# A change to a kernel

A Trainium2 kernel in raw Bass. Each change is traced through the code before it is run; then its result is given, and at the end why.

## The inputs

From the reference program:

~~~python
D_MODEL = 2048
BATCH = 1
SEQ = 512
DEPTH = 2
N_MIXERS = 4
MIX_WIDTH = D_MODEL
GROUP_WIDTH = MIX_WIDTH // N_MIXERS
HEAD_DIM = 128
N_HEADS = GROUP_WIDTH // HEAD_DIM
GLA_DK = HEAD_DIM // 2
GLA_DV = HEAD_DIM
GLA_RANK = 16
GLA_GATE_NORM = 16.0
GLA_CHUNK = 64
SWA_KV_HEADS = N_HEADS // 2
SWA_WINDOW = 128
DIFF_DQK = HEAD_DIM // 2
DIFF_BLOCK = 128
GDN_CONV = 4
GDN_CHUNK = 64
NORM_EPS = 1e-6
PROJ_SIZES = (
    N_HEADS * GLA_DK, N_HEADS * GLA_DK, N_HEADS * GLA_DV, GLA_RANK, GROUP_WIDTH,
    N_HEADS * HEAD_DIM, SWA_KV_HEADS * HEAD_DIM, SWA_KV_HEADS * HEAD_DIM, GROUP_WIDTH,
    N_HEADS * 2 * DIFF_DQK, N_HEADS * 2 * DIFF_DQK, N_HEADS * HEAD_DIM, GROUP_WIDTH,
    3 * GROUP_WIDTH, N_HEADS, N_HEADS, GROUP_WIDTH,
)
PROJ_WIDTH = 7192
kernel_name = "hybrid_parallel_heads_gla_swa_diff_gdn"
_drawn_inputs = setup_inputs
def setup_inputs(seed: int = 0) -> dict:
    key = jax.random.key(seed)
    ks = jax.random.split(key, 20)
    f32 = jnp.float32
    nrm = lambda k, shape: jax.random.normal(k, shape, f32)
    dt = jnp.exp(jax.random.uniform(ks[17], (DEPTH, N_HEADS), f32) * (math.log(0.1) - math.log(0.001)) + math.log(0.001))
    return {
        'x': nrm(ks[0], (BATCH, SEQ, D_MODEL)),
        'norm_g': 1.0 + 0.02 * nrm(ks[1], (DEPTH, D_MODEL)),
        'w_in': nrm(ks[2], (DEPTH, D_MODEL, PROJ_WIDTH)) * D_MODEL ** -0.5,
        'w_out': nrm(ks[3], (DEPTH, MIX_WIDTH, D_MODEL)) * MIX_WIDTH ** -0.5,
        'gla_w_lr2': nrm(ks[4], (DEPTH, GLA_RANK, N_HEADS * GLA_DK)) * GLA_RANK ** -0.5,
        'gla_b_lr2': 0.1 * nrm(ks[5], (DEPTH, N_HEADS * GLA_DK)),
        'gla_norm_g': 1.0 + 0.02 * nrm(ks[6], (DEPTH, GLA_DV)),
        'swa_q_norm_g': 1.0 + 0.02 * nrm(ks[7], (DEPTH, HEAD_DIM)),
        'swa_k_norm_g': 1.0 + 0.02 * nrm(ks[8], (DEPTH, HEAD_DIM)),
        'swa_sinks': nrm(ks[9], (DEPTH, N_HEADS)),
        'diff_q_norm_g': 1.0 + 0.02 * nrm(ks[10], (DEPTH, DIFF_DQK)),
        'diff_k_norm_g': 1.0 + 0.02 * nrm(ks[11], (DEPTH, DIFF_DQK)),
        'diff_lambda': 0.1 * nrm(ks[12], (DEPTH, 4, DIFF_DQK)),
        'diff_subln_g': 1.0 + 0.02 * nrm(ks[13], (DEPTH, HEAD_DIM)),
        'gdn_conv_w': nrm(ks[14], (DEPTH, GDN_CONV, 3 * GROUP_WIDTH)) * GDN_CONV ** -0.5,
        'gdn_A_log': jnp.log(jax.random.uniform(ks[15], (DEPTH, N_HEADS), f32, 1.0, 16.0)),
        'gdn_dt_bias': dt + jnp.log(-jnp.expm1(-dt)),
        'gdn_norm_g': 1.0 + 0.02 * nrm(ks[16], (DEPTH, HEAD_DIM)),
    }
def setup_inputs(seed=0):
    import zlib
    import numpy as np
    out = dict(_drawn_inputs(seed))
    spreads = {}
    factors = {'gla_b_lr2': 3.2,
     'gla_norm_g': 6.782,
     'swa_q_norm_g': 8.0,
     'swa_k_norm_g': 8.0,
     'diff_q_norm_g': 8.0,
     'diff_k_norm_g': 8.0,
     'diff_lambda': 4.35,
     'diff_subln_g': 8.0,
     'gdn_norm_g': 7.168,
     'swa_sinks': 64.0}
    for name, (base, spread) in spreads.items():
        noise = np.random.default_rng([zlib.crc32(name.encode()), seed]).standard_normal(out[name].shape)
        drawn = base * np.exp(spread * noise) if base else spread * noise
        out[name] = __import__('jax').numpy.asarray(drawn.astype(out[name].dtype))
    for name, factor in factors.items():
        out[name] = (out[name] * factor).astype(out[name].dtype)
    return out
~~~

## The kernel

This version passes the check below. Parts that the changes do not touch are left out, as marked.

~~~python
import math
from contextlib import ExitStack
import concourse.bass as bass
import numpy as np
from concourse import mybir
F32 = mybir.dt.float32
F32R = mybir.dt.float32r
U8 = mybir.dt.uint8
ALU = mybir.AluOpType
ACT = mybir.ActivationFunctionType
AX = mybir.AxisListType
P = 128
# ... lines 13 to 16 left out
HEADS, HD, DK = 4, 128, 64
CH = 64
# ... lines 19 to 23 left out
OFF = dict(aq=0, av=512, alr=1024, az=1040, bq=1552, bkv=2064, bz=2576, cq=3088, ck=3600, cv=4112, cz=4624,
           dq=5136, dk=5648, dv=6160, dbeta=6672, da=6676, dz=6680)
# ... lines 26 to 38 left out
SLOT = dict(dq=4, dk=5, dv=8, dz=3, bz=4, az=5, aq=6, av=7, bq=11, bkv=9, cq=3, ck=11, cv=12, cz=5)
# ... lines 40 to 43 left out
CONV = dict(dq=10, dk=11, dv=12)
# ... lines 45 to 52 left out
BLK = 32
GAP = 9
class Steps:
    def __init__(self, sem, steps, before=0):
        self.sem, self.steps, self.before = sem, steps, before
# ... lines 58 to 71 left out
        out = [f"{a}{'.' if a else ''}{x}" for a in out for x in r]
    return [fmt + x for x in out] if fmt else out
T = range(TILES)
H = range(HEADS)
SUBST = range(BLK - 2, 0, -1)
TWOS = range(TILES // 2)
def gdn_pe():
    out = []
# ... lines 80 to 86 stand in the diff
def gdn_act():
    out = []
    for u in TWOS:
        a, b = 2 * u, 2 * u + 1
        out += [f"{t}.{x}" for t in (a, b) for x in "sqk ex lnk rk irk".split()]
# ... lines 92 to 98 stand in the diff
    out = ["0.kn", "1.kn"] + [f"{t}.dx{h}" for t in (0, 1) for h in H]
    for u in TWOS:
        a, b = 2 * u, 2 * u + 1
        out += [f"{a}.{x}" for x in "red ke nb ei".split()]
# ... lines 103 to 114 stand in the diff
        out += [f"{b}.{x}" for x in "rn0 rn1 rn2 rn qs".split()] + [f"{a}.redo", f"{a}.mo"] + ([f"{a+2}.kn"] if u + 1 < len(TWOS) else []) + [f"{b}.w"]
        out += [f"{a}.{x}" for x in y] + ([f"{b}.s{x}" for x in ("0", "1", "2", "")] if b < TILES - 1 else [])
        out += [f"{b}.o"] + ([f"{b+2}.dx{h}" for h in H] + [f"{b+2}.kn"] if u + 1 < len(TWOS) else [])
    return out + [f"{TILES-1}.{x}" for x in ["redo", "mo"] + y]
QUADS = range(P // BLK)
def gla_pe():
    out = []
# ... lines 122 to 124 left out
def gla_act():
    out = []
    for t in T:
        out += [f"{t}.{x}" for x in "abs e l eb enb gate".split()]
        out += [f"{m}.{x}" for m in ([t - 1] if t else []) + ([t] if t == TILES - 1 else []) for x in "sqo0 sqo1 lno ro".split()]
    return out
def gla_dve():
    out = []
    for t in T:
        out += [f"{t}.{x}" for x in "g gh gl qd ki".split() + [f"qk{r}{c}" for r in QUADS for c in QUADS]]
        out += [f"{t}.d{j}{c}" for j in range(2) for c in QUADS] + [f"{t}.at0", f"{t}.at1"]
        out += ([f"{t-1}.redo"] + [f"{t-1}.y{h}" for h in H] if t else [])
        out += [f"{t}.{x}" for x in ("u0 s00 s01 u1 s10 s11" if t < TILES - 1 else "u0 s00 s01").split()]
        out += [f"{t}.g3"]
    return out + [f"{TILES-1}.{x}" for x in "redo y0 y1 y2 y3".split()]
def swa_pe():
    out = []
    for t in T:
        out += ([f"{t-1}.pv"] if t else []) + [f"{t}.{x}" for x in "s0 s1 pt0 pt1".split()]
    return out + [f"{TILES-1}.pv"]
def swa_act():
    return [f"{t}.{x}" for t in T for x in ("gate p0 p1 p2 p3 es" if t else "gate p0 p1 p2 p3 es PT0").split()]
def swa_dve():
    out = []
    for t in T:
        out += [f"{t}.{x}" for x in ("b0 b1 b2 b3" if t == 0 else "b0 b1 b2 b3 cm").split()]
        out += [f"{t}.{x}" for x in "mx mxs nm es g3 den rd".split()]
        out += [f"{t}.{x}" for x in ("PT1 y0 y1 y2 y3" if t == 0 else "PTp PTo y0 y1 y2 y3").split()]
    return out
TURNED = "k0 k1".split()
NORM_ACT = "ck lnc rc".split()
# ... lines 156 to 191 left out
def hybrid_trunk(nc, x, wstream, wsmall, pcol, prow, wlr, cf, masks, out, rows, hops):
    ctx = ExitStack()
    with ctx:
# ... lines 195 to 198 left out
        slots = sb("slots", [P, SLOTS, TILES, GW])
# ... lines 200 to 232 left out
        def unit(n, k):
            return slot(n)[:, k].rearrange("p (h c) -> p h c", h=HEADS)
        gen = [general[:, i].rearrange("p (h c) -> p h c", h=HEADS) for i in range(2)]
        ident = cf_sb[:, 0:128]
        upto, after, upto_all, after_all = (cf_sb[:, 128 * i:128 * i + 128] for i in range(1, 5))
# ... lines 238 to 251 left out
        banks = ctx.enter_context(nc.psum_tensor("mix", [P, 4, GW], F32))
        mix = [banks[:, i] for i in range(4)]
        mh = [m.rearrange("p (h c) -> p h c", h=HEADS) for m in mix]
        U = dict(S=unit(8, 0), W=unit(8, 1), R=(unit(8, 3), unit(7, 3)), QS=(unit(8, 2), gen[1]),
                 KE=(unit(9, 0), unit(9, 1)), QK=(unit(9, 2), unit(9, 3)), NT=(unit(7, 0), unit(7, 1)),
                 EX=(unit(6, 0), unit(6, 1)), EI=(unit(6, 2), unit(6, 3)), TT=(unit(13, 0), unit(13, 1)))
        U["QN"] = U["EI"] + (gen[1], unit(9, 1))
        U["SQ"] = slot(13)[:, 2:4].rearrange("p a (h c) -> p (a h) c", h=HEADS)
        two_tt = slot(13)[:, 0:2].rearrange("p a (h c) -> p (a h) c", h=HEADS)
# ... lines 261 to 275 stand in the diff
                   redo=general[:, 0, 64 * i + 28:64 * i + 32], mo=general[:, 0, 64 * i + 32:64 * i + 36])
              for i in range(2)]
        s12 = slot(12).rearrange("p a b -> p (a b)")
        s13 = slot(13).rearrange("p a b -> p (a b)")
        V = dict(T0=s12[:, 128:384], G=s12[:, 384:640], EB=s12[:, 640:896],
                 ENB=s13[:, 512:768], EBT=s12[:, 0:128].rearrange("p (j q c) -> p j q c", j=2, q=2),
                 QD=s13[:, 0:256], KI=s13[:, 256:512],
                 GH=halves[:, 0:256], GL=halves[:, 256:512], UPTO=halves[:, 512:640],
                 QKT=(s12[:, 1536:2048], s12[:, 1024:1536]), GATE=unit(13, 3), SQO=gen[1], AT=gen[0],
# ... lines 285 to 287 left out
        W = dict(QT=slot(QT_SLOT), KT=s6[:, 0:1024].rearrange("p (g n) -> p g n", g=2), GATE=unit(6, 3),
# ... lines 289 to 294 left out
        Z = dict(S=((f10[0], f10[1]), (f10[2], f10[3])), WT=(unit(4, 0), unit(4, 1)), OS=unit(4, 2), SQO=unit(4, 3),
# ... lines 296 to 298 left out
                 GATE=unit(13, 0))
# ... lines 300 to 322 left out
        acc_ready, acc_free = sem("acc_ready"), sem("acc_free")
# ... lines 324 to 356 left out
        CONV_DVE = Steps(sem("conv_dve"), [x for c in ("dq", "dk", "dv") for b in range(5)
                                           for x in ([f"{c}{b}{s}" for s in ("t2", "t1", "t0")] if b < 4 else []) +
                                           ([f"{c}{b-1}mul"] if b else [])])
        CONV_ACT = Steps(sem("conv_act"), [x for c in ("dq", "dk", "dv")
                                           for x in [f"{c}{b}t3" for b in range(4)] + [f"{c}{b}" for b in range(4)]])
        D_PE = Steps(sem("gdn_pe"), gdn_pe())
        D_ACT = Steps(sem("gdn_act"), gdn_act())
        D_DVE = Steps(sem("gdn_dve"), gdn_dve())
# ... lines 365 to 460 left out
        def _(pe):
# ... lines 462 to 482 left out
            def project(l, q, kt0, kts, act_kt, turned=False, ahead=None, mixer=None, stages=1, skip=0,
                        spread=1.0, last_of=True):
                slots_n, given = int(spread * 2 * (kts - skip)), 0
                for k in range(kts):
# ... lines 487 to 494 left out
                    for b in range(4):
                        if k == 0:
                            pe.wait_ge(acc_free, acc_free_value(l, q, b))
                        c = slice(b * P, b * P + P)
# ... lines 499 to 515 left out
                assert not mixer or given == stages
                if mixer and last_of:
                    for _ in mixer:
                        pass
            def gdn(l):
                q, k, v = (slot(CONV[c]) for c in ("dq", "dk", "dv"))
                def quarters():
                    for x in range(2):
# ... lines 524 to 530 stand in the diff
                    last.then_inc(D_PE.sem, D_PE.one(step))
                def dve_at(step):
                    pe.wait_ge(D_DVE.sem, D_DVE.at(l, step))
                def act_at(step):
                    pe.wait_ge(D_ACT.sem, D_ACT.at(l, step))
                def products(t, bank, lhsT, rhs, step):
                    for h in H:
                        last = nc.tensor.matmul(mh[bank][:, h], lhsT[:, h], rhs[:, h], start=True, stop=True)
                    done(f"{t}.{step}", last)
                for u in TWOS:
                    a, b = 2 * u, 2 * u + 1
                    ka, qa, kb, qb = (s[:, :, t * P:t * P + P] for t in (a, b) for s in (k, q))
                    if u:
                        dve_at(f"{a-1}.o")
# ... lines 545 to 551 left out
                    products(a, 0, ka, qa, "kq")
                    products(b, 1, kb, qb, "kq")
                    yield
                    for _ in range(GAP):
                        yield
                    dve_at(f"u{u}.in{P // BLK - 1}")
                    plain()
                    for x, n, h, js, j, rs_, r, ns in quarters():
# ... lines 560 to 571 stand in the diff
                                                start=True, stop=True)
                    done(f"u{u}.q", last)
# ... lines 574 to 603 stand in the diff
                    dve_at(f"{a}.w")
                    products(a, 1, U["KE"][0], U["W"], "s")
                    products(a, 0, U["QK"][0], U["W"], "o")
                    yield
                    dve_at(f"{a}.s")
                    products(b, 2, kb, U["S"], "ks")
                    products(b, 3, qb, U["S"], "qs")
                    yield
                    dve_at(f"{a}.o")
                    dve_at(f"{b}.rn")
                    products(b, 0, U["TT"][1], U["R"][1], "tr")
                    yield
                    dve_at(f"{b}.w")
# ... lines 617 to 620 left out
            def gla(l, t):
# ... lines 622 to 624 left out
                else:
                    pe.wait_ge(D_DVE.sem, D_DVE.at(l, f"{TILES-1}.y3"))
                pe.wait_ge(wlr_in, l * 16 + 16)
                nc.tensor.matmul(mix[1][:, 0:256], smT[:, t * P:t * P + P], wlr_sb[:, :],
# ... lines 629 to 631 left out
                for part in ("GH", "GL"):
                    last = nc.tensor.matmul(mix[0][:, 0:256], V["UPTO"], V[part],
# ... lines 634 to 637 left out
                def from_state(t):
                    pe.wait_ge(A_DVE.sem, A_DVE.at(l, f"{t}.s11" if t < TILES - 1 else f"{t}.s01"))
                    for h in H:
                        b, p = slice(DK * (h % 2), DK * (h % 2) + DK), h // 2
                        for j in range(2):
                            r = slice(CH * j, CH * j + CH)
                            last = nc.tensor.matmul(mh[3 - h % 2][r, h ^ 1], V["QKT"][t % 2][b, P * p + CH * j:P * p + CH * j + CH],
# ... lines 645 to 668 left out
                if t:
                    pe.wait_ge(A_DVE.sem, A_DVE.at(l, f"{t-1}.y3"))
# ... lines 671 to 676 left out
            def swa(l, t):
# ... lines 678 to 693 left out
                else:
                    yield
                    pe.wait_ge(A_DVE.sem, A_DVE.at(l, f"{TILES-1}.y3"))
# ... lines 697 to 700 left out
                else:
                    pe.wait_ge(B_DVE.sem, B_DVE.at(l, f"{t-1}.y3"))
# ... lines 703 to 712 left out
                for i in range(2):
# ... lines 714 to 716 left out
                    last.then_inc(B_PE.sem, B_PE.one(f"{t}.pt{i}"))
# ... lines 718 to 721 left out
            def dif(l, t):
# ... lines 723 to 726 left out
                def long_scores(g):
# ... lines 728 to 731 left out
                    else:
                        pe.wait_ge(B_DVE.sem, B_DVE.at(l, f"{TILES-1}.y3"))
# ... lines 734 to 761 left out
                        last = nc.tensor.transpose(mh[2][:, h], Z["S"][h // 2][0][:, 256 * (h % 2):256 * (h % 2) + P],
                                                   ident)
# ... lines 764 to 810 left out
            def turn_y(l):
                pe.wait_ge(C_DVE.sem, C_DVE.at(l, "0.y3"))
# ... lines 813 to 869 left out
        def _(act):
# ... lines 871 to 913 left out
            def w_hi_first(g):
# ... lines 915 to 918 left out
                for k in range(2):
                    if g == 0:
                        act.wait_ge((first_raw_in, raw_in[0])[k], 16)
                    nc.scalar.activation(w_hi[:, g % HI, k], w_raw[:, g % RAW, k], ACT.Copy).then_inc(hi_made, 1)
# ... lines 923 to 937 left out
            for l in range(DEPTH):
# ... lines 939 to 982 left out
                nc.scalar.activation(decs[:, :, :, :].rearrange("p a t h -> p (a t h)"), mix[3][:, 0:48], ACT.Exp) \
# ... lines 984 to 986 left out
                conv_gate("dv")
# ... lines 988 to 990 left out
                def out_scale(t):
                    mo = gs[t % 2]["mo"]
                    act.wait_ge(D_DVE.sem, D_DVE.at(l, f"{t}.mo"))
                    nc.scalar.activation(mo, mo, ACT.Ln).then_inc(D_ACT.sem, D_ACT.one(f"{t}.lno"))
                    act.wait_ge(D_ACT.sem, D_ACT.at(l, f"{t}.lno"))
                    nc.scalar.activation(mo, mo, ACT.Exp, scale=-0.5).then_inc(D_ACT.sem, D_ACT.one(f"{t}.ro"))
                def gdn():
                    w = lambda st, step: act.wait_ge(st.sem, st.at(l, step))
                    s = lambda step: (D_ACT.sem, D_ACT.one(step))
                    def natural(t):
                        G = gs[t % 2]
                        w(D_DVE, f"{t}.kn")
                        nc.scalar.activation(U["SQ"][:, 4:8], U["KE"][t % 2], ACT.Square).then_inc(*s(f"{t}.sqk"))
                        w(D_DVE, f"{t}.dx3")
                        nc.scalar.activation(U["EX"][t % 2], U["EX"][t % 2], ACT.Exp).then_inc(*s(f"{t}.ex"))
                        w(D_DVE, f"{t}.red")
                        nc.scalar.activation(G["lnk"], G["ss"][:, 4:8], ACT.Ln, bias=eps_t[:, :]) \
                            .then_inc(*s(f"{t}.lnk"))
                        w(D_ACT, f"{t}.lnk")
                        nc.scalar.activation(G["rk"], G["lnk"], ACT.Exp, scale=-1.0).then_inc(*s(f"{t}.rk"))
                        nc.scalar.activation(G["irk"], G["lnk"], ACT.Exp, scale=0.5).then_inc(*s(f"{t}.irk"))
                    def q_squares(t):
                        w(D_DVE, f"{t}.qn")
                        nc.scalar.activation(U["QN"][t], U["QN"][t], ACT.Square).then_inc(*s(f"{t}.sqq"))
                    for u in TWOS:
                        a, b = 2 * u, 2 * u + 1
                        natural(a)
                        yield
                        natural(b)
                        yield
                        for t in (a, b):
                            x = t % 2
                            w(D_DVE, f"{t}.nt3")
# ... lines 1024 to 1031 stand in the diff
                        yield
                        for i in range(GAP):
                            yield
                            if u == 0 and i < TILES:
                                if i == 0:
# ... lines 1037 to 1053 stand in the diff
                        w(D_DVE, f"{a}.o")
                        nc.scalar.activation(U["W"], U["QS"][0], ACT.Square).then_inc(*s(f"{a}.sqo"))
                        yield
                        yield
                        out_scale(a)
                        yield
                        w(D_DVE, f"{b}.o")
                        nc.scalar.activation(U["W"], U["QS"][1], ACT.Square).then_inc(*s(f"{b}.sqo"))
                        yield
                delta = gdn()
                for c, n in GDN_STAGES.items():
                    for _ in range(n - 1):
                        next(delta)
                    if c == "bz":
                        act.wait_ge(D_DVE.sem, D_DVE.at(l, f"{TILES-1}.g3"))
                    if c == "aq":
                        act.wait_ge(D_DVE.sem, D_DVE.at(l, f"{TILES-1}.qk"))
# ... lines 1071 to 1084 left out
                for t in T:
# ... lines 1086 to 1088 left out
                    nc.scalar.activation(V["T0"], mix[1][:, 0:256], ACT.Abs).then_inc(*s("abs"))
# ... lines 1090 to 1094 left out
                    nc.scalar.activation(V["EB"], mix[0][:, 0:256], ACT.Exp, scale=1.0 / 16).then_inc(*s("eb"))
                    nc.scalar.activation(V["ENB"], mix[0][:, 0:256], ACT.Exp, scale=-1.0 / 16).then_inc(*s("enb"))
# ... lines 1097 to 1100 left out
                    for m in ([t - 1] if t else []) + ([t] if t == TILES - 1 else []):
# ... lines 1102 to 1105 left out
                        for i in range(2):
                            nc.scalar.activation(V["SQO"][:, i::2], mh[3 - i][:, 1 - i::2], ACT.Square) \
                                .then_inc(A_ACT.sem, A_ACT.one(f"{m}.sqo{i}"))
                        act.wait_ge(A_DVE.sem, A_DVE.at(l, f"{m}.redo"))
                        nc.scalar.activation(sa, ss[:, 0:4], ACT.Ln, bias=eps_t[:, :], scale=1.0 / HD) \
                            .then_inc(A_ACT.sem, A_ACT.one(f"{m}.lno"))
                        act.wait_ge(A_ACT.sem, A_ACT.at(l, f"{m}.lno"))
                        nc.scalar.activation(sa, sa, ACT.Exp, scale=-0.5).then_inc(A_ACT.sem, A_ACT.one(f"{m}.ro"))
# ... lines 1114 to 1168 left out
                def hop_back(t):
                    act.wait_ge(hop_out, 32 * (TILES * l + t + 1))
                    for i, c in enumerate(("cq", "ck")):
                        for r in range(P // BLK):
                            to = (ws[:, :], slot(SLOT[c])[:, t])[i]
# ... lines 1174 to 1182 left out
                act.wait_ge(A_DVE.sem, A_DVE.at(l, f"{TILES-1}.y3"))
# ... lines 1184 to 1224 left out
                act.wait_ge(B_DVE.sem, B_DVE.at(l, f"{TILES-1}.y3"))
# ... lines 1226 to 1236 left out
                def dif_scale(t):
                    act.wait_ge(C_DVE.sem, C_DVE.at(l, f"{t}.redo"))
                    nc.scalar.activation(stat[:, 44:48], ss[:, 0:4], ACT.Ln, bias=eps_t[:, :], scale=1.0 / HD) \
                        .then_inc(C_ACT.sem, C_ACT.one(f"{t}.lno"))
                    act.wait_ge(C_ACT.sem, C_ACT.at(l, f"{t}.lno"))
                    nc.scalar.activation(stat[:, 44:48], stat[:, 44:48], ACT.Exp, scale=-0.5) \
                        .then_inc(C_ACT.sem, C_ACT.one(f"{t}.ro"))
                for t in back:
# ... lines 1245 to 1269 left out
                    if t == 0:
                        w(C_PE, "t")
                        nc.scalar.activation(Z["WTS"][:, 0:HEADS], mh[2], ACT.Copy).then_inc(*s("wT"))
# ... lines 1273 to 1281 left out
                    nc.scalar.activation(Z["SQO"], Z["OS"], ACT.Square).then_inc(*s("sqo"))
# ... lines 1283 to 1300 left out
        def _(dve):
# ... lines 1302 to 1356 left out
            def gate(St, l, t, Zs, tmp):
                dve.wait_ge({id(D_DVE): D_ACT, id(A_DVE): A_ACT, id(B_DVE): B_ACT, id(C_DVE): C_ACT}[id(St)].sem,
# ... lines 1359 to 1379 left out
            for l in range(DEPTH):
# ... lines 1381 to 1397 left out
                dve.tensor_tensor(smT[0:SMALL_ROWS, :], mix[0][0:SMALL_ROWS, :], rrow[0:SMALL_ROWS, :], ALU.mult).then_inc(*si("smT"))
# ... lines 1399 to 1424 left out
                def decayed(t):
                    for h in H:
                        dve.tensor_scalar(U["EX"][t % 2][:, h], unit(5, t)[:, h], glog[:, t, h:h + 1], 0.0,
                                          ALU.subtract, ALU.min).then_inc(D_DVE.sem, D_DVE.one(f"{t}.dx{h}"))
# ... lines 1429 to 1439 left out
                gw = lambda st, step: dve.wait_ge(st.sem, st.at(l, step))
                gi = lambda step: (D_DVE.sem, D_DVE.one(step))
                def turned_tile(c, t, dst, step):
                    src = slot(CONV[c])[:, :, t * P:t * P + P].rearrange("p h (r c) -> p h r c", c=BLK)
                    for r in range(P // BLK):
                        for f in range(P // BLK):
                            rs_, fs = slice(BLK * r, BLK * r + BLK), slice(BLK * f, BLK * f + BLK)
                            last = dve.transpose(dst[rs_, :, fs], src[fs, :, r])
                    last.then_inc(*gi(f"{t}.{step}"))
# ... lines 1449 to 1487 left out
                dve.memset(two_tt, 0.0).then_inc(*si("zero_tt"))
# ... lines 1489 to 1491 left out
                def gdn_mean(t):
                    G = gs[t % 2]
                    gw(D_ACT, f"{t}.sqo")
                    dve.reduce_sum(G["redo"], U["W"], AX.X).then_inc(*gi(f"{t}.redo"))
                    gw(D_DVE, f"{t}.redo")
                    dve.scalar_tensor_tensor(G["mo"], G["redo"], 1.0 / HD, G["cq"], ALU.mult, ALU.add) \
                        .then_inc(*gi(f"{t}.mo"))
                def gdn_out(t):
# ... lines 1500 to 1502 left out
                    for h in H:
                        dve.scalar_tensor_tensor(gz[:, h], U["QS"][t % 2][:, h], gs[t % 2]["mo"][:, h:h + 1], gz[:, h],
                                                 ALU.mult, ALU.mult).then_inc(*gi(f"{t}.y{h}"))
                def sums_of(t):
                    G, x = gs[t % 2], t % 2
                    gw(D_ACT, f"{t}.sqk")
                    dve.reduce_sum(G["ss"][:, 4:8], U["SQ"][:, 4:8], AX.X).then_inc(*gi(f"{t}.red"))
                    if t < TILES - 1:
                        gw(S_ACT, "decs")
                        dve.tensor_tensor(U["KE"][x], U["KE"][x], cols(decs[:, 1, t]), ALU.mult) \
                            .then_inc(*gi(f"{t}.ke"))
                def q_sums(t):
                    G = gs[t % 2]
                    gw(D_ACT, f"{t}.sqq")
                    dve.reduce_sum(G["ss"][:, 0:4], U["QN"][t], AX.X).then_inc(*gi(f"{t}.redq"))
                    gw(D_DVE, f"{t}.redq")
                    dve.tensor_scalar(G["cq"], G["ss"][:, 0:4], EPS, EPS * HD, ALU.add, ALU.mult) \
                        .then_inc(*gi(f"{t}.cq"))
                def gates_of(t):
                    G, x = gs[t % 2], t % 2
                    gw(D_ACT, f"{t}.irk")
                    dve.tensor_tensor(G["nb"], nbeta[:, t], G["rk"], ALU.mult).then_inc(*gi(f"{t}.nb"))
                    dve.tensor_tensor(U["EI"][x], U["EX"][x], heads(upto_all), ALU.mult).then_inc(*gi(f"{t}.ei"))
                def gram(t):
# ... lines 1527 to 1529 left out
                    for h in H:
                        dve.scalar_tensor_tensor(U["NT"][x][:, h], mh[2 + x][:, h], G["nb"][:, h:h + 1],
                                                 U["EX"][x][:, h], ALU.mult, ALU.mult).then_inc(*gi(f"{t}.nt{h}"))
                def masked(t):
                    gw(D_PE, f"{t}.kq")
                    gw(D_DVE, f"{t}.ei")
                    dve.tensor_tensor(U["QK"][t % 2], mh[t % 2], U["EI"][t % 2], ALU.mult).then_inc(*gi(f"{t}.qk"))
                def values_of(t):
                    R = U["R"][t % 2]
                    gw(D_DVE, f"{t}.vn")
                    dve.scalar_tensor_tensor(R, R, 1.0 if t else -1.0, cols(gs[t % 2]["irk"]),
                                             ALU.mult, ALU.mult).then_inc(*gi(f"{t}.r"))
                def old_state(t):
                    R = U["R"][t % 2]
                    gw(D_PE, f"{t}.ks")
                    gw(D_DVE, f"{t}.r")
                    for h in H:
                        dve.scalar_tensor_tensor(R[:, h], mh[2][:, h], decs[:, 0, t, h:h + 1], R[:, h],
                                                 ALU.mult, ALU.subtract).then_inc(*gi(f"{t}.{('rn0', 'rn1', 'rn2', 'rn')[h]}"))
                    gw(D_PE, f"{t}.qs")
                    dve.tensor_tensor(U["QS"][t % 2], mh[3], cols(decs[:, 0, t]), ALU.mult).then_inc(*gi(f"{t}.qs"))
                def new_values(t):
                    gw(D_PE, f"{t}.tr")
                    dve.tensor_tensor(U["W"], mh[0], cols(gs[t % 2]["nb"]), ALU.mult).then_inc(*gi(f"{t}.w"))
                def new_state(t):
                    gw(D_PE, f"{t}.s")
                    if t:
                        for h in H:
                            dve.scalar_tensor_tensor(U["S"][:, h], U["S"][:, h], decs[:, 2, t, h:h + 1], mh[1][:, h],
                                                     ALU.mult, ALU.add).then_inc(*gi(f"{t}.{('s0', 's1', 's2', 's')[h]}"))
                    else:
                        dve.tensor_copy(U["S"], mh[1]).then_inc(*gi(f"{t}.s"))
                def outputs(t):
                    gw(D_PE, f"{t}.o")
                    if t:
                        gw(D_DVE, f"{t}.qs")
                        dve.tensor_tensor(U["QS"][t % 2], mh[0], U["QS"][t % 2], ALU.add).then_inc(*gi(f"{t}.o"))
                    else:
                        dve.tensor_copy(U["QS"][0], mh[0]).then_inc(*gi(f"{t}.o"))
                def block_inverse(u):
                    gw(D_ACT, f"{2*u+1}.cut{P // BLK - 1}")
                    dve.tensor_tensor(N_blk, N_blk, after_blk.unsqueeze(1).broadcast_to([P, 8, BLK]), ALU.mult) \
                        .then_inc(*gi(f"u{u}.up"))
                    gw(D_DVE, f"u{u}.up")
                    dve.tensor_tensor(Y_blk, N_blk, diag_blk.unsqueeze(1).broadcast_to([P, 8, BLK]), ALU.add) \
                        .then_inc(*gi(f"u{u}.first"))
                    done = "first"
                    for i in SUBST:
                        n = BLK - 1 - i
                        gw(D_DVE, f"u{u}.{done}")
                        nc.vector.stream_shuffle(row_blk[:, :, 0:n], Y_blk[:, :, i + 1:], [i] * BLK) \
                            .then_inc(*gi(f"u{u}.row{i}"))
                        gw(D_DVE, f"u{u}.row{i}")
                        dve.tensor_tensor(part_blk[:, :, 0:n], row_blk[:, :, 0:n],
                                          N_blk[:, :, i:i + 1].broadcast_to([P, 8, n]), ALU.mult) \
                            .then_inc(*gi(f"u{u}.part{i}"))
                        gw(D_DVE, f"u{u}.part{i}")
                        dve.tensor_tensor(Y_blk[:, :, i + 1:], part_blk[:, :, 0:n], Y_blk[:, :, i + 1:], ALU.add) \
                            .then_inc(*gi(f"u{u}.sum{i}"))
                        done = f"sum{i}"
                    gw(D_DVE, f"u{u}.{done}")
                    for i in range(P // BLK):
                        r, c = slice(BLK * i, BLK * i + BLK), BLK * i % CH
                        dve.transpose(X2_cols[r, :, c:c + BLK], Y_blk[r]).then_inc(*gi(f"u{u}.in{i}"))
                gw(CONV_DVE, "dv3mul")
                for u in TWOS:
                    a, b = 2 * u, 2 * u + 1
                    sums_of(a)
                    gates_of(a)
                    if u:
                        gdn_mean(a - 1)
                    sums_of(b)
                    dve.memset(X2_cols, 0.0).then_inc(*gi(f"u{u}.xi"))
                    gates_of(b)
                    gram(a)
# ... lines 1605 to 1610 stand in the diff
                    if u:
                        gdn_out(a - 1)
# ... lines 1613 to 1629 stand in the diff
                        old_state(a)
                    new_values(a)
                    new_state(a)
                    outputs(a)
                    if u + 1 < len(TWOS):
                        decayed(a + 2)
                    q_sums(a)
# ... lines 1637 to 1639 left out
                    if u + 1 < len(TWOS):
                        turned_tile("dk", a + 2, U["KE"][0], "kn")
# ... lines 1642 to 1646 left out
                    if u + 1 < len(TWOS):
                        decayed(b + 2)
                        turned_tile("dk", b + 2, U["KE"][1], "kn")
                gdn_mean(TILES - 1)
                gdn_out(TILES - 1)
                dve.wait_ge(D_DVE.sem, D_DVE.at(l, f"{TILES-1}.y3"))
                dve.memset(V["S"][:, 0], 0.0).then_inc(A_DVE.sem, A_DVE.one("zero_s"))
                dve.memset(V["AT"], 0.0).then_inc(A_DVE.sem, A_DVE.one("zero_a"))
                dve.tensor_copy(V["UPTO"], upto).then_inc(A_DVE.sem, A_DVE.one("upto"))
                def swa_queries():
# ... lines 1657 to 1662 left out
                    for r in range(P // BLK):
                        for f in range(P // BLK):
                            rs_, fs = slice(BLK * r, BLK * r + BLK), slice(BLK * f, BLK * f + BLK)
# ... lines 1666 to 1694 left out
                def turn_bz(t, rows):
                    dve.wait_ge(B_DVE.sem, B_DVE.at(l, f"{t}.y3"))
# ... lines 1697 to 1716 left out
                def outputs(t):
                    gz = slot(SLOT["az"])[:, t].rearrange("p (h c) -> p h c", h=HEADS)
                    dve.wait_ge(A_ACT.sem, A_ACT.at(l, f"{t}.ro"))
# ... lines 1720 to 1723 left out
                for t in T:
# ... lines 1725 to 1742 left out
                    for r in QUADS:
                        for c in QUADS:
                            rows, cs = slice(BLK * r, BLK * r + BLK), slice(BLK * c, BLK * c + BLK)
                            dve.transpose(turned[cs, :, rows], both[rows, :, cs]).then_inc(*s(f"qk{r}{c}"))
# ... lines 1747 to 1761 left out
                    for j in range(2 if t < TILES - 1 else 1):
# ... lines 1763 to 1765 left out
                        dve.tensor_tensor(new, mh[j][:, 0:2], old, ALU.add).then_inc(*s(f"u{j}"))
# ... lines 1767 to 1818 left out
                for t in T:
# ... lines 1820 to 1858 left out
                    else:
                        dve.tensor_copy(W["PT"][:, 2:4, 0:P],
                                        mix[1][:, :].rearrange("p (h c) -> p h c", h=2)[:, :, 0:P]).then_inc(*s("PT1"))
# ... lines 1862 to 1873 left out
                def turn_cz(t):
                    dve.wait_ge(C_DVE.sem, C_DVE.at(l, f"{t}.y3"))
# ... lines 1876 to 1897 left out
                def dif_sum(t):
                    dve.wait_ge(C_ACT.sem, C_ACT.at(l, f"{t}.sqo"))
                    dve.reduce_sum(ss[:, 0:4], Z["SQO"], AX.X).then_inc(C_DVE.sem, C_DVE.one(f"{t}.redo"))
                def dif_out(t):
                    gz = slot(SLOT["cz"])[:, t].rearrange("p (h c) -> p h c", h=HEADS)
                    dve.wait_ge(C_ACT.sem, C_ACT.at(l, f"{t}.ro"))
# ... lines 1904 to 1907 left out
                for t in back:
# ... lines 1909 to 1916 left out
                                dve.scalar_tensor_tensor(Z["S"][g][m][:, 256 * i:256 * i + n],
                                                         dist[:, 384 - P * t:384 - P * t + n], -SLOPES_C[h],
                                                         mix[2 * g + m][:, 256 * i:256 * i + n], ALU.mult, ALU.add) \
# ... lines 1920 to 1934 left out
                            dve.scalar_tensor_tensor(Z["S"][g][0][:, c], Z["S"][g][1][:, c], stat[:, 24 + h:25 + h],
                                                     Z["S"][g][0][:, c], ALU.mult, ALU.add).then_inc(*s(f"w{h}"))
# ... lines 1937 to 2000 left out
                    dve.tensor_tensor(Z["OS"], mh[3], cols(stat[:, 16:24:2]), ALU.mult).then_inc(*s("os"))
# ... lines 2002 to 2092 left out
~~~

## The check

Each version is built for the chip and then run in the instruction-level simulator with its race detector on. The run must end, and the outputs must be finite and agree with the reference within bounds. A version can fail by a data race, a semaphore race, a deadlock, NaN or inf, wrong values, a read of memory that it has not written, or a refusal by the build. The simulator fills memory that was never written with NaN and refuses most reads of bytes that still belong to an earlier tile.

## Change 1, to the kernel above

~~~diff
--- before.py
+++ after.py
@@ -80,7 +80,7 @@
     for u in TWOS:
         a, b = 2 * u, 2 * u + 1
         out += [f"{a}.kk", f"{b}.kk", f"{a}.kq", f"{b}.kq"]
-        out += [f"u{u}.{x}" for x in ("y", "tx", "q", "fin")]
+        out += [f"u{u}.{x}" for x in ("y", "q", "fin")]
         out += ([f"{a}.ks", f"{a}.qs"] if u else []) + [f"u{u}.pt", f"{a}.tr", f"{a}.s", f"{a}.o", f"{b}.ks", f"{b}.qs"]
         out += [f"{b}.tr"] + ([f"{b}.s"] if b < TILES - 1 else []) + [f"{b}.o"]
     return out
@@ -92,7 +92,9 @@
         out += [f"{t}.cut{i}" for t in (a, b) for i in range(P // BLK)] + ([f"{t}.gate" for t in T] if u == 0 else [])
         if u:
             out += [f"{a-1}.lno", f"{a-1}.ro"]
-        out += [f"u{u}.y", f"u{u}.y7", f"u{u}.tt0", f"{a}.sqq", f"u{u}.tt2", f"{b}.sqq", f"{a}.sqo", f"{a}.lno", f"{a}.ro", f"{b}.sqo"]
+        out += [f"u{u}.xt{i}{r}" for i in range(P // BLK) for r in range(2)] + [f"u{u}.y"]
+        out += [f"u{u}.td{i}" for i in range(P // BLK)] + [f"u{u}.y70", f"u{u}.y71", f"{a}.sqq", f"u{u}.pt0", f"u{u}.pt1"]
+        out += [f"{b}.sqq", f"{a}.sqo", f"{a}.lno", f"{a}.ro", f"{b}.sqo"]
     return out + [f"{TILES-1}.lno", f"{TILES-1}.ro"]
 def gdn_dve():
     y = "y0 y1 y2 y3".split()
@@ -103,12 +105,12 @@
         if u:
             out += [f"{a-1}.redo", f"{a-1}.mo"]
         out += [f"{b}.red"] + ([f"{b}.ke"] if b < TILES - 1 else []) + [f"u{u}.xi", f"{b}.nb", f"{b}.ei"]
-        out += [f"{t}.nt{h}" for t in (a, b) for h in H] + [f"{a}.qk", f"{b}.qk", f"u{u}.up", f"u{u}.first"]
+        out += [f"{t}.nt{h}" for t in (a, b) for h in H] + [f"{a}.qk", f"{b}.qk", f"u{u}.xz", f"u{u}.up", f"u{u}.first"]
         out += [f"u{u}.{x}{i}" for i in SUBST for x in ("row", "part", "sum")]
         out += [f"u{u}.in{i}" for i in range(P // BLK)] + [f"{a}.vn", f"{a}.r"]
         out += [f"{a-1}.{x}" for x in y] if u else [f"{t}.g3" for t in T]
-        out += [f"u{u}.xt", f"{b}.vn", f"u{u}.x", f"{a}.qn"]
-        out += [f"u{u}.tt1", f"{b}.r", f"{b}.qn"] + ([f"{a}.{x}" for x in "rn0 rn1 rn2 rn qs".split()] if u else []) + [f"{a}.w"]
+        out += [f"{b}.vn", f"u{u}.x", f"u{u}.tb1", f"u{u}.tb3", f"{a}.qn"]
+        out += [f"{b}.r", f"{b}.qn"] + ([f"{a}.{x}" for x in "rn0 rn1 rn2 rn qs".split()] if u else []) + [f"{a}.w"]
         out += ([f"{a}.s{h}" for h in range(3)] if u else []) + [f"{a}.s", f"{a}.o"]
         out += [f"{a+2}.dx{h}" for h in H] if u + 1 < len(TWOS) else []
         out += [f"{t}.{x}" for t in (a, b) for x in ("redq", "cq")]
@@ -261,15 +263,15 @@
         X2 = slot(13)[:, 2].rearrange("p (n r c) -> p n r c", n=4, r=2)
         X2_by_r = slot(13)[:, 2].rearrange("p (n r c) -> p r n c", n=4, r=2)
         X2_cols = slot(13)[:, 2].rearrange("p (n c) -> p n c", n=8)
-        XT2 = unit(7, 2)
+        XT2 = U["EX"][0]
         N_blk, Y_blk = (slot(7)[:, 2, 8 * BLK * i:8 * BLK * (i + 1)].rearrange("p (n c) -> p n c", n=8) for i in range(2))
         row_blk, part_blk = (mix[2 + i][:, 0:8 * BLK].rearrange("p (n c) -> p n c", n=8) for i in range(2))
         Y2 = slot(13)[:, 3].rearrange("p (j c) -> p j c", j=2)
         Y7 = slot(7)[CH:P, 2].rearrange("p (n c) -> p n c", n=8)
         y_out = banks[:, 2:4, 0:256]
         p_out = banks[:, 2:4, 256:512]
-        end_fin = mix[0].rearrange("p (n c) -> p n c", n=8)
-        end_pt = mix[1].rearrange("p (n c) -> p n c", n=8)
+        end_y7 = mix[1][:, 0:256].rearrange("p (h c) -> p h c", h=HEADS)
+        end_pt = mix[1][:, 256:512].rearrange("p (h c) -> p h c", h=HEADS)
         gs = [dict(ss=general[:, 0, 64 * i:64 * i + 8], lnk=general[:, 0, 64 * i + 8:64 * i + 12],
                    rk=general[:, 0, 64 * i + 12:64 * i + 16], irk=general[:, 0, 64 * i + 16:64 * i + 20],
                    nb=general[:, 0, 64 * i + 20:64 * i + 24], cq=general[:, 0, 64 * i + 24:64 * i + 28],
@@ -524,7 +526,7 @@
                         for g in range(2):
                             for j in range(2):
                                 for r in range(2):
-                                    n = 2 * g + x
+                                    n = 2 * x + g
                                     yield (x, n, 2 * g + r, slice(CH * j, CH * j + CH), j, slice(CH * r, CH * r + CH), r,
                                            slice(CH * n, CH * n + CH))
                 def done(step, last):
@@ -560,12 +562,8 @@
                         last = nc.tensor.matmul(y_out[rs_, j, ns], U["NT"][x][js, h, js], X2[js, n, r],
                                                 start=True, stop=True)
                     done(f"u{u}.y", last)
-                    for n in range(4):
-                        last = nc.tensor.transpose(mh[1][:, n], X2[:, n].rearrange("p r c -> p (r c)"), ident)
-                    done(f"u{u}.tx", last)
                     yield
                     act_at(f"u{u}.y")
-                    dve_at(f"u{u}.xt")
                     plain()
                     for x, n, h, js, j, rs_, r, ns in quarters():
                         last = nc.tensor.matmul(p_out[js, r, ns], XT2[rs_, n, js], Y2[rs_, j, ns],
@@ -574,30 +572,25 @@
                     yield
                     dve_at(f"u{u}.x")
                     plain()
-                    for x in range(2):
-                        for h in H:
-                            n, r = 2 * (h // 2) + x, h % 2
-                            for j in range(2):
-                                js = slice(CH * j, CH * j + CH)
-                                nc.tensor.matmul(end_fin[js, 4 * x + h], X2[js, n, r], ident[js, js],
-                                                 start=True, stop=True)
-                            last = nc.tensor.matmul(end_pt[CH:P, 4 * x + h], U["NT"][x][0:CH, h, CH:P], X2[0:CH, n, r],
-                                                    start=True, stop=True)
+                    for h in H:
+                        for x in range(2):
+                            last = nc.tensor.matmul(end_y7[CH * x:CH * x + CH, h], U["NT"][x][0:CH, h, CH:P],
+                                                    X2_cols[0:CH, 4 * x + h], start=True, stop=True)
                     done(f"u{u}.fin", last)
                     if u:
                         products(a, 2, ka, U["S"], "ks")
                         products(a, 3, qa, U["S"], "qs")
                     yield
-                    act_at(f"u{u}.y7")
-                    dve_at(f"u{u}.tt1")
+                    act_at(f"u{u}.y71")
+                    dve_at(f"u{u}.tb3")
                     plain()
-                    for x in range(2):
-                        for h in H:
-                            last = nc.tensor.matmul(end_pt[0:CH, 4 * x + h], Y7[:, 4 * x + h],
+                    for h in H:
+                        for x in range(2):
+                            last = nc.tensor.matmul(end_pt[CH * x:CH * x + CH, h], Y7[:, 4 * x + h],
                                                     U["TT"][x][CH:P, h, CH:P], start=True, stop=True)
                     done(f"u{u}.pt", last)
                     yield
-                    act_at(f"u{u}.tt2")
+                    act_at(f"u{u}.pt1")
                     dve_at(f"{a}.rn" if u else f"{a}.r")
                     products(a, 0, U["TT"][0], U["R"][0], "tr")
                     yield
@@ -1024,8 +1017,7 @@
                             for i in range(P // BLK):
                                 r = slice(BLK * i, BLK * i + BLK)
                                 nc.scalar.activation(
-                                    N_blk[r].rearrange("p (g x r) c -> p g x r c", g=2, x=2)[:, :, x],
-                                    U["NT"][x][r, :, r].rearrange("p (g r) c -> p g r c", g=2), ACT.Copy) \
+                                    N_blk[r, 4 * x:4 * x + 4], U["NT"][x][r, :, r], ACT.Copy) \
                                     .then_inc(*s(f"{t}.cut{i}"))
                         if u:
                             out_scale(a - 1)
@@ -1037,17 +1029,31 @@
                                     act.wait_ge(acc_free, acc_free_after(l, CHUNKS.index("dz"), 3))
                                 nc.scalar.activation(slot(SLOT["bz"])[:, i], slot(SLOT["dz"])[:, i], ACT.Tanh) \
                                     .then_inc(*s(f"{i}.gate"))
+                        w(D_DVE, f"u{u}.sum{SUBST[-1]}")
+                        by_r = Y_blk.rearrange("p (n r) c -> p r n c", r=2)
+                        for i in range(P // BLK):
+                            for r in range(2):
+                                to = CH * r + BLK * (i % 2)
+                                nc.scalar.activation(XT2[to:to + BLK, :, BLK * i:BLK * i + BLK],
+                                                     by_r[BLK * i:BLK * i + BLK, r], ACT.Copy) \
+                                    .then_inc(*s(f"u{u}.xt{i}{r}"))
                         w(D_PE, f"u{u}.y")
                         nc.scalar.activation(Y2, y_out, ACT.Copy).then_inc(*s(f"u{u}.y"))
+                        for i in range(P // BLK):
+                            r = slice(BLK * i, BLK * i + BLK)
+                            nc.scalar.activation(two_tt[r, :, r], Y_blk[r], ACT.Copy).then_inc(*s(f"u{u}.td{i}"))
                         yield
                         yield
                         w(D_PE, f"u{u}.fin")
-                        nc.scalar.activation(Y7, end_pt[CH:P], ACT.Copy).then_inc(*s(f"u{u}.y7"))
-                        nc.scalar.activation(two_tt[0:CH, :, 0:CH], end_fin[0:CH], ACT.Copy).then_inc(*s(f"u{u}.tt0"))
+                        for x in range(2):
+                            nc.scalar.activation(Y7[:, 4 * x:4 * x + 4], end_y7[CH * x:CH * x + CH], ACT.Copy) \
+                                .then_inc(*s(f"u{u}.y7{x}"))
                         q_squares(a)
                         yield
                         w(D_PE, f"u{u}.pt")
-                        nc.scalar.activation(two_tt[0:CH, :, CH:P], end_pt[0:CH], ACT.Copy).then_inc(*s(f"u{u}.tt2"))
+                        for x in range(2):
+                            nc.scalar.activation(two_tt[0:CH, 4 * x:4 * x + 4, CH:P], end_pt[CH * x:CH * x + CH],
+                                                 ACT.Copy).then_inc(*s(f"u{u}.pt{x}"))
                         q_squares(b)
                         yield
                         yield
@@ -1605,6 +1611,8 @@
                     gram(b)
                     masked(a)
                     masked(b)
+                    gw(D_DVE, f"{b}.nt3")
+                    dve.memset(XT2, 0.0).then_inc(*gi(f"u{u}.xz"))
                     block_inverse(u)
                     turned_tile("dv", a, U["R"][0], "vn")
                     values_of(a)
@@ -1613,17 +1621,17 @@
                     else:
                         for t in T:
                             gate(D_DVE, l, t, slot(SLOT["dz"])[:, t], slot(SLOT["bz"])[:, t])
-                    gw(D_PE, f"u{u}.tx")
-                    dve.tensor_copy(XT2, mh[1]).then_inc(*gi(f"u{u}.xt"))
                     turned_tile("dv", b, U["R"][1], "vn")
                     gw(D_PE, f"u{u}.q")
                     plain()
                     dve.copy_predicated(X2_by_r, m_x[LEVELS - 1][:, 0:CH].unsqueeze(1).unsqueeze(1)
                                         .broadcast_to([P, 2, 4, CH]),
                                         p_out.rearrange("p r (n c) -> p r n c", n=4)).then_inc(*gi(f"u{u}.x"))
+                    gw(D_DVE, f"u{u}.x")
+                    for i in (1, 3):
+                        dve.transpose(two_tt[BLK * (i - 1):BLK * i, :, BLK * i:BLK * i + BLK],
+                                      X2_cols[BLK * i:BLK * i + BLK, :, 0:BLK]).then_inc(*gi(f"u{u}.tb{i}"))
                     turned_tile("dq", a, U["QN"][a], "qn")
-                    gw(D_PE, f"u{u}.fin")
-                    dve.tensor_copy(two_tt[CH:P, :, CH:P], end_fin[CH:P]).then_inc(*gi(f"u{u}.tt1"))
                     values_of(b)
                     turned_tile("dq", b, U["QN"][b], "qn")
                     if u:
~~~

### Trace

1. The diff, in order.
- `gdn_pe`: `tx` leaves.
- `gdn_act`: `xt{i}{r}`, `td{i}`, `y70`, `y71`, `pt0`, `pt1` enter. `y7`, `tt0`, `tt2` leave.
- `gdn_dve`: `xz`, `tb1`, `tb3` enter. `xt`, `tt1` leave.
- Buffers: `XT2` moves from `unit(7, 2)` to `U["EX"][0]`, which is `unit(6, 0)`. `end_fin` in bank 0 goes. `end_y7` and `end_pt` are the two halves of bank 1.
- `quarters`: `n = 2 * x + g`.
- PE: the `tx` transposes and the `end_fin` products go. `fin` and `pt` write 64-partition halves chosen by x.
- ACT: the cuts use index 4x+h, followed by `xt`, `td`, split `y7` and split `pt`.
- DVE: memset of `XT2`, and two sets of transposes into `two_tt`. The `xt` and `tt1` copies go.

2. Are the step lists in program order? ACT for u=0: cuts, gates, then `xt00 xt01 xt10 ... xt31`, `y`, `td0..td3`, `y70`, `y71`, `0.sqq`, `pt0`, `pt1`, `1.sqq`. For u=1, `1.lno` and `1.ro` precede `xt`, matching `out_scale(a - 1)` before the gap. DVE: `{a}.qk`, `{b}.qk`, `xz`, `up`, `first`, the substitution, `in0..in3`, `vn`, `r`, gates or `y`, `{b}.vn`, `x`, `tb1`, `tb3`, `{a}.qn`, `{b}.r`. The code follows these. PE emits `y`, `q`, `fin`. No remaining wait names `tx`, `xt`, `tt0`, `tt1`, `tt2` or bare `y7`.

3. Does the new n agree everywhere? `X2_cols` splits as 2n+r = 4x+2g+r = 4x+h. The cut writes `N_blk[r, 4 * x:4 * x + 4]` from `[32,4,32]`. For x=1, g=0, r=1 the index is 5, which is h=1 of tile b. `end_y7` reads `X2_cols[0:CH, 4 * x + h]`, and `two_tt` is ordered by 4x+h too. The indexing agrees.

4. Does `xt` rebuild the old transpose? `X2_cols[32i+k, n, c+j]` equals `Y_blk[32i+j, n, k]` with c = 32(i%2). The old `XT2[64r+c+j, n, 32i+k]` therefore equals `Y_blk[32i+j, 2n+r, k]`. The new write starts at `to = CH * r + BLK * (i % 2)`: 0 and 64 for i=0, 32 and 96 for i=3. Columns and values match. Other blocks need zero, which `dve.memset(XT2, 0.0)` supplies. ACT waits `sum1`, later than `xz`, and PE's `q` waits `act_at(f"u{u}.y")`, later than every `xt`. The contents are right if nobody else writes there.

5. Is `two_tt` complete? `td` writes the diagonal 32-blocks from `Y_blk`, which already holds X transposed. `tb1` and `tb3` turn `X2_cols[32:64, :, 0:32]` and `[96:128, :, 0:32]` into the blocks above the diagonal. They follow `gw(D_DVE, f"u{u}.x")`. The top right 64-block comes from `pt`, and the rest keeps `zero_tt`. `pt` waits `y71` (after `td3`) and `tb3`, and `tr` waits `pt1`. All bytes are written before use.

6. Can `Y7` destroy `Y_blk` early? It spans slot 7 tile 2, partitions 64 to 127. The DVE readers end at `in3`, before `x`, and `fin` waits `x`. The ACT reader `td` is earlier on ACT's strict FIFO, which the Trainium skill's TensorE page states for that queue. The overlap is a read followed by a write on that one engine, so no changed value is consumed.

7. Do the bank 1 halves collide? `fin` puts both halves on row tile 0:64 with column tiles 0 and 64. `pt` uses row tile 64:128, and waits `y71`, so `fin` has finished and ACT has read it. Bank 1's earlier reader `masked(b)` precedes `x`, which `fin` awaits. Each product is a single `start=True, stop=True`, so clearing bits loses no sum. Bank 0 is next written by `tr`, after `masked(a)`. This place closes.

8. Who else touches slot 6 tile 0? For u=0, `a.ei` and `a.nt` are the old readers, and `gw(D_DVE, f"{b}.nt3")` covers them. The next writer, `decayed(2)`, comes after DVE waited on PE `u0.q`. Trip 0 closes.

9. For u=1 there is another owner: `SLOT` gives `aq=6`. The ACT chunk loop gates that chunk by
`if c == "aq": act.wait_ge(D_DVE.sem, D_DVE.at(l, f"{TILES-1}.qk"))`.
That is `3.qk`, formerly the last access to slot 6: `masked(3)` reads `U["EI"][1]`. The new list continues `3.qk, u1.xz, u1.up, ...`, so `XT2` starts its second life one tick after the release point. The wait was not moved.

10. Is the `aq` evacuation perhaps so late on ACT that u=1 is over? `GDN_STAGES` and the evacuation body are left out. Printed evidence bears on it. If `delta` had already passed `w(D_PE, f"u{u}.y")` for u=1, the `3.qk` wait would be redundant, because PE's `y` waits `u1.in3`, later than `3.qk`. Also `U["QN"] = U["EI"] + (gen[1], unit(9,1))` sends tiles 2 and 3 away from slot 6, while tiles 0 and 1 use `unit(6, 2)` and `unit(6, 3)`. That layout fits slot 6 being surrendered during u=1, within the nine `GAP` yields while DVE substitutes. The exact stage is not printed, so this is strong inference.

11. Under that placement, the orders are these. ACT passes at `3.qk` and evacuates `aq` into slot 6. DVE needs only its own `3.nt3` for `dve.memset(XT2, 0.0)` and waits for no `aq` evacuation. Count for u=1: `3.qk` = v, `xz` completes at v+1, ACT is freed at v. Neither write of tile 0 waits for the other. The Trainium skill's overview says the engines run in parallel unless a semaphore intervenes. The two writes are an unordered write pair on the same SBUF bytes.

12. Could PE order it through the accumulators? `acc_free` and `acc_ready` order projection banks against their evacuation. PE's GDN part before `q` waits `u1.in3` only when `y` is issued. With `aq` evacuated in the gap, its accumulation precedes that, so no edge from `xz` reaches ACT. Later ACT's `xt` writes would also overwrite `aq` tile 0, giving wrong GLA queries or keys, though only after the racing pair.

13. Operand legality: the ACT copies shift by whole 32- or 64-partition blocks, with matching shapes `[32,4,32]` and `[64,4,64]`. PSUM is read by ACT in fp32. The DVE transposes are `[32,8,32]` tiles in SBUF. No refusal or new wait cycle appears: `xt` needs only DVE `sum1`, which needs the ACT cuts before it.

14. Weighing: the arithmetic, zeroing, bank use and step lists hold. The fault is the lifetime of `XT2` in slot 6 for u=1 against `aq`, released at `3.qk` before `u1.xz`. A data race is met first; overwritten `aq` values would come behind it. The remaining doubt is the unprinted stage table, since an `aq` evacuation after `u1.q` would make the reuse safe. The forecast is a data race.

Verdict before the run: it fails with a data race (chance of passing: 17 in 100).

### Result

The version failed with a data race.

~~~text
RaceCondition: Single-core race (core 0)
WRITE(slots) without proper synchronization with prior op WRITE(slots) which is DVE instruction #444, but this WRITE is only synchronized with DVE instructions through #443.
Prior Instruction I-14049 : DVE Memset wait:S[gdn_dve]>=191 out=[dt.float32@slots_set+6144:[[22528, 128], [1, 512]]] mode=Const constant=0  update:S[gdn_dve]++1
Current Instruction I-12142 : ACT Activation wait:S[acc_ready]>=19 out=[dt.float32@slots_set+6144:[[22528, 128], [1, 512]]] in=[dt.float32@acc0_set:[[512, 128], [1, 512]], 0, dt.float32@xr_set:[[128, 128], [1, 1]], 0] func=ActivationFunctionType.Copy  update:S[acc_free]++1
~~~

## Trying a fix

Step 9 found it: the Memset waiting for `gdn_dve` 191 is `u1.xz`, DVE #444; the ACT Copy out of `acc0_set` is the `aq` evacuation, covered through #443. Waiting for `u1.q` could deadlock ACT before `xt`; trip 1 needs another buffer, `U["W"]`, idle from `1.redo` to `2.w`.

~~~diff
--- before.py
+++ after.py
@@ -264,5 +264,5 @@
         X2_by_r = slot(13)[:, 2].rearrange("p (n r c) -> p r n c", n=4, r=2)
         X2_cols = slot(13)[:, 2].rearrange("p (n c) -> p n c", n=8)
-        XT2 = U["EX"][0]
+        XT2 = (U["EX"][0], U["W"])
         N_blk, Y_blk = (slot(7)[:, 2, 8 * BLK * i:8 * BLK * (i + 1)].rearrange("p (n c) -> p n c", n=8) for i in range(2))
         row_blk, part_blk = (mix[2 + i][:, 0:8 * BLK].rearrange("p (n c) -> p n c", n=8) for i in range(2))
@@ -567,5 +567,5 @@
                     plain()
                     for x, n, h, js, j, rs_, r, ns in quarters():
-                        last = nc.tensor.matmul(p_out[js, r, ns], XT2[rs_, n, js], Y2[rs_, j, ns],
+                        last = nc.tensor.matmul(p_out[js, r, ns], XT2[u][rs_, n, js], Y2[rs_, j, ns],
                                                 start=True, stop=True)
                     done(f"u{u}.q", last)
@@ -1035,5 +1035,5 @@
                             for r in range(2):
                                 to = CH * r + BLK * (i % 2)
-                                nc.scalar.activation(XT2[to:to + BLK, :, BLK * i:BLK * i + BLK],
+                                nc.scalar.activation(XT2[u][to:to + BLK, :, BLK * i:BLK * i + BLK],
                                                      by_r[BLK * i:BLK * i + BLK, r], ACT.Copy) \
                                     .then_inc(*s(f"u{u}.xt{i}{r}"))
@@ -1613,5 +1613,5 @@
                     masked(b)
                     gw(D_DVE, f"{b}.nt3")
-                    dve.memset(XT2, 0.0).then_inc(*gi(f"u{u}.xz"))
+                    dve.memset(XT2[u], 0.0).then_inc(*gi(f"u{u}.xz"))
                     block_inverse(u)
                     turned_tile("dv", a, U["R"][0], "vn")
~~~

Trip 1 leaves slot 6, so the release at `3.qk` is again its last use. `gdn_mean(1)` waits for `1.sqo` and `1.redo` before `u1.xz`, and `2.w` waits for PE `2.tr`, later than `u1.q`; the new tenancy of `U["W"]` is ordered at both ends. No step count or space total changes. The remaining risk is a second fault in later, previously hidden work, such as an owner of slot 7 in left-out lines. Chance of passing: 83 in 100.

The patched version failed with a data race.

~~~text
RaceCondition: Single-core race (core 0)
WRITE(slots) without proper synchronization with prior op READ(slots) which is Activation instruction #188, but this WRITE is only synchronized with Activation instructions through #185.
Prior Instruction I-12162 : ACT Activation out=[dt.float32@slots_set+1462336:[[22528, 32], [128, 8], [1, 32]]] in=[dt.float32@slots_set+1451264:[[22528, 32], [1, 256]], 0, 1, 0] func=ActivationFunctionType.Copy  update:S[gdn_act]++1
Current Instruction I-12166 : ACT Activation out=[dt.float32@slots_set+1451264:[[22528, 64], [1, 256]]] in=[dt.float32@mix_set+131584:[[2048, 64], [1, 256]], 0, 1, 0] func=ActivationFunctionType.Copy  update:S[gdn_act]++1
~~~

### A second try, on top of the first

The first race is gone: the `aq` evacuation, I-12142, now passes, and a fault it hid shows. The prior read is `td2`: `Y_blk` from partition 64, 256 columns of slot 7 tile 2, into `two_tt` column 64. The current write is `y71`, which sends bank 1 partitions 64 to 127 into `Y7` columns 256 to 511, the same bytes. ACT increments run `y` #185, `td0` to `td3` #186 to #189. `y71` waits for PE `fin`, behind `q`, which waited for `u{u}.y` only, hence #185. Step 6 took ACT's queue order as sufficient, but the detector wants a completion. `td3` overlaps likewise. A repair needs ACT to wait for `td3` before `y70` and `y71`. Elsewhere the printed `xt` reads precede `y`, and `tb3` is awaited before `pt`.

~~~diff
--- before.py
+++ after.py
@@ -1046,4 +1046,5 @@
                         yield
                         w(D_PE, f"u{u}.fin")
+                        w(D_ACT, f"u{u}.td{P // BLK - 1}")
                         for x in range(2):
                             nc.scalar.activation(Y7[:, 4 * x:4 * x + 4], end_y7[CH * x:CH * x + CH], ACT.Copy) \
~~~

The new wait counts `td3`, and with it `td0` to `td2`, before either half of `Y7` is written, in both trips. It cannot deadlock: ACT issues the four copies earlier, and they depend on nothing later. The later `y70` increment comes after the wait, so the count stays safe. No tick is added to a list. A further race in the rest of the second trip or in left-out users of slots 7 and 13 remains possible, though the printed orders hold. Chance of passing: 85 in 100.

The patched version passed the check.

The pass confirms the two patches together: `XT2` off slot 6 in trip 1, and `td3` complete before the `Y7` copies; the first failed alone, the second was not run alone, and nothing was run on a chip. They cure both reported faults and keep the change. "before `y70` and `y71`" asks too much: `y70` writes columns 0 to 255, the `N_blk` half, so it needs no wait for `td3`. The wait could stand before `y71` alone, or before PE's `fin`; neither place was run. The numbers #185 to #189 are the message's ACT instruction numbers, not counts of `gdn_act`.

## Why change 1 failed

Two rules decide the case. The first comes from the code: a wait chain must order a slot's new owner on another engine after the buffer's last old use. Before the change `XT2` lay in slot 7, so `masked(3)` was the last user of slot 6 and the `aq` wait was enough.

The second comes from the detector: an ACT or DVE compute write over bytes that an earlier compute instruction of the same engine read needs a wait chain covering the read's completion, or an explicit drain; queue order is not counted. Before the change only DVE read `Y_blk`, and PE's wait for `x` covered those reads. The change made ACT a reader as well.

On a chip the first fault would do harm. ACT and DVE run in parallel by the Trainium skill's overview. The `aq` Copy also precedes `xt` on ACT; `xt` then overwrites blocks of `aq` tile 0 (not run). For the second, the runs show a missing order and no changed value.

The trace in hindsight. The forecast was right about the kind of failure and the first fault; step 9 decided it.

Step 10 rested on the unprinted `GDN_STAGES` ("strong inference"); the result bears out its placement of the `aq` Copy ahead of ACT's later waits on u=1. That also supports step 12's overwrite by `xt`; the patched version lacks it, because `XT2` leaves slot 6 in that trip.

Step 6 fell short. It saw that `Y7` covers bytes that `td` reads, and let ACT's strict FIFO settle the order. The run after the first try refused that pair, so the claim that no changed value is consumed did not answer what the check asks. Step 14's search for faults therefore stopped one short: a second race stood behind the first.

To carry over. When a scratch buffer moves into a slot that a later chunk takes over, find the exact step that the new owner's wait names in the ordered list, and check that the scratch's first and last accesses in the final iteration come no later, or that another wait chain orders the new owner after them. Where an ACT or DVE compute instruction overwrites bytes that an earlier compute instruction of the same engine has read, look for a wait that covers the read, or an explicit drain; queue order alone does not satisfy the check.
